# A change to a kernel

A Trainium2 kernel in Tile. Each change is traced through the code before it is run; then its result is given, and at the end why.

## The inputs

From the reference program:

~~~python
D_MODEL = 1024
BATCH = 1
SEQ = 512
DEPTH = 1
GRID_W = 64
CTX_LEN = 256
N_FOURIER_GROUPS = 4
FOURIER_GROUP_W = 128
FOURIER_W = N_FOURIER_GROUPS * FOURIER_GROUP_W
N_HEADS = 8
QK_NOPE = 64
QK_ROPE = 32
HEAD_QK = QK_NOPE + QK_ROPE
V_DIM = 64
Q_LORA = 256
KV_LORA = 128
MLA_W = N_HEADS * V_DIM
N_BRANCH = 2
D_FF = 4 * D_MODEL
D_IN = FOURIER_W + Q_LORA + KV_LORA + QK_ROPE + N_BRANCH * D_MODEL
ROPE_THETA = 10000.0
Q_BLOCK = 128
EPS = 1e-6
D_MIX = D_MODEL
D_CONV = D_MIX // 2
D_MLSTM = D_MIX - D_CONV
N_HEADS_2 = 4
HEAD_DIM = D_MLSTM // N_HEADS_2
CONV_WIDTH = 31
QK_CONV_WIDTH = 4
CHUNK = 128
N_GROUPS = 4
EXPERTS_PER_GROUP = 8
N_EXPERTS = N_GROUPS * EXPERTS_PER_GROUP
TOP_K = 2
D_EXPERT = D_MODEL // 2
MOE_BLOCK = 256
F_BIAS_LO = 3.0
F_BIAS_HI = 6.0
D_IN_2 = 2 * D_CONV + 4 * D_MLSTM + 2 * N_HEADS_2
_drawn_inputs = setup_inputs
def setup_inputs(seed=0):
    out = dict(first_inputs(seed))
    for name, value in second_inputs(seed + 1).items():
        if name != "x":
            out[name + "_2"] = value
    return out
def setup_inputs(seed=0):
    import zlib
    import numpy as np
    out = dict(_drawn_inputs(seed))
    spreads = {}
    factors = {'ctx': 3.928,
     'norm1_g': 4.459,
     'b_gate': 8.0,
     'q_norm_g': 8.0,
     'kv_norm_g': 8.0,
     'q_gain': 8.0,
     'k_gain': 8.0,
     'conv_b_2': 3.221,
     'conv_ln_g_2': 4.904,
     'conv_ln_b_2': 4.77,
     'qk_conv_b_2': 5.825,
     'mlstm_norm_g_2': 3.062,
     'norm_ffn_g_2': 2.908,
     'router_group_b_2': 8.0,
     'router_expert_b_2': 5.622,
     'final_norm_g_2': 2.806}
    for name, (base, spread) in spreads.items():
        noise = np.random.default_rng([zlib.crc32(name.encode()), seed]).standard_normal(out[name].shape)
        drawn = base * np.exp(spread * noise) if base else spread * noise
        out[name] = __import__('jax').numpy.asarray(drawn.astype(out[name].dtype))
    for name, factor in factors.items():
        out[name] = (out[name] * factor).astype(out[name].dtype)
    return out
~~~

## The kernel

This version passes the check below. Parts that the changes do not touch are left out, as marked.

~~~python
import math
from contextlib import ExitStack, contextmanager
import numpy as np
import concourse.bass as bass
import concourse.tile as tile
from concourse import mybir
from concourse._compat import with_exitstack
F32 = mybir.dt.float32
F32R = mybir.dt.float32r
BF = mybir.dt.bfloat16
I32 = mybir.dt.int32
AF = mybir.ActivationFunctionType
OP = mybir.AluOpType
AX = mybir.AxisListType
PSUM = bass.MemoryType.PSUM
DRAM = bass.MemoryType.DRAM
D = 1024
S = 512
NCTX = 256
KC = D // 128
NH = 8
HQK = 96
HID = 4096
NE = 32
FIX = 3
EPS = 1e-6
# ... lines 27 to 63 left out
def _rope():
    rows = S // 64
    row = np.repeat(np.arange(rows, dtype=np.float32), 64)
# ... lines 67 to 74 left out
VEC = {}
# ... lines 76 to 82 left out
ROW = {}
# ... lines 84 to 86 left out
    ROW[_name] = (_n, _n + _w)
    _n += _w
NROW = _n
def lay_out(p):
# ... lines 91 to 107 left out
    def unit(d):
# ... lines 109 to 121 left out
        if k == "dftg":
            n = np.arange(128)[:, None]
            half = (1 - 2 * (n % 2)) / math.sqrt(S)
# ... lines 125 to 153 left out
    def put(n, b):
        lo, hi = VEC[n]
# ... lines 156 to 177 left out
    put("conv_w", a["conv_w_2"][0].reshape(31, 4, 128).transpose(2, 1, 0))
    put("qk_w", a["qk_conv_w_2"][0].reshape(4, 8, 128).transpose(2, 1, 0))
    row = np.concatenate([
# ... lines 181 to 184 left out
    def tk(t):
        return t.reshape(4, 128, 32).transpose(1, 0, 2)
    rope = np.stack([tk(cos), tk(ssin)], axis=1)
    i = np.arange(128)
    cst = np.zeros((128, 5, 128), f)
    cst[:, 0] = np.eye(128)
    cst[:, 1] = i[:, None] <= i[None, :]
    cst[:, 2] = np.where(i[:, None] > i[None, :], 1e30, 0.0)
    cst[:, 3] = i[None, :]
    cst[:, 4, 0:32] = 32 - i[:32]
    cst[:, 4, 32:36] = 4 - i[:4]
# ... lines 196 to 210 stand in the diff
    nc = tc.nc
    act, dve, pool, pe = nc.scalar, nc.vector, nc.gpsimd, nc.tensor
    dbg = dbg or {}
    guards = {}
    def opened(name, **kw):
        g = tc.tile_pool(name=name, bufs=1, reuse_waits="tile", **kw)
        p = g.__enter__()
        guards[name] = g
        return p
    def closed(*names):
        for n in names:
            guards.pop(n).__exit__(None, None, None)
    ctx.callback(lambda: closed(*reversed(list(guards))))
    cp = opened("const")
    ws = opened("wst")
    wh = opened("whl")
    banks = {"p": opened("ps", space=PSUM), "mm": 4}
# ... lines 228 to 233 stand in the diff
        if len(shape) == 3:
            t = t.rearrange("p (a b) -> p a b", a=shape[1])
        elif len(shape) == 4:
            t = t.rearrange("p (a b c) -> p a b c", a=shape[1], b=shape[2])
        return t
    def pbig(*shape):
        return shaped(banks["p"].tile([128, 1024], F32, tag="big", name="big", bufs=2), shape or (128, 1024))
    def pmm(*shape):
        return shaped(banks["p"].tile([128, 512], F32, tag="mm", name="mm", bufs=banks["mm"]), shape or (128, 512))
    def pside():
        if banks["mm"] == 4:
            return pmm()
        return banks["p"].tile([128, 512], F32, tag="side", name="side", bufs=4 - banks["mm"])
    vec = cp.tile([128, NVEC], F32, name="vec")
    cst = cp.tile([128, 5, 128], F32, name="cst")
    cv = cp.tile([128, 2, 8], F32, name="cv")
    rowa = cp.tile([128, ROW["rb"][1]], F32, name="rowa")
    ident = cst[:, 0]
    ones = cp.tile([128, 128], F32, name="ones")
    cmat = cp.tile([128, KC, 32], F32, name="cmat")
    def V(n, j=0, p=128):
        lo, hi = VEC[n]
        return vec[:p, lo + j:lo + j + 1]
    def VV(n, a=0, b=None):
        lo, hi = VEC[n]
        return vec[:, lo + a:(hi if b is None else lo + b)]
# ... lines 260 to 269 left out
    class Stream:
        WB = 3
        LA = 2
        def __init__(self):
            self.first = 1 << 30
            self.items = []
            self.tiles = {}
            self.issued = [0, 0]
            self.keep = []
# ... lines 279 to 286 left out
        def add(self, src, what=None):
            self.items.append(src)
            return len(self.items) - 1
        def slot(self, i):
# ... lines 291 to 299 stand in the diff
        def issue(self, upto, queue=nc.sync):
            if self.order is None and upto >= self.first:
                upto = min(upto, self.first + 6 * FIX - 3)
            x = int(upto >= self.first)
            while self.issued[x] <= min(upto, (self.first, len(self.items))[x] - 1):
                i = self.issued[x]
                t = self.slot(i)
                src = self.items[i]
                if type(src) is tuple:
                    n, e, h = src
                    src = {"g": egv, "u": euv, "d": edv}[n]
                    src = src[e] if e < FIX else src[bass.ds(self.nth(e), 1)].rearrange("o p n -> (o p) n")
                    src = src[:, 2048 * h:2048 * h + 2048]
                dst = t
                if len(src.shape) == 3:
                    dst = t.rearrange("p (a b) -> p a b", a=src.shape[1])
                d = queue.dma_start(dst, src)
                if x:
                    n = 6 if len(self.items) - i > 24 else 2
                    if i - n in self.loads:
                        after(d, self.loads[i - n])
                    self.loads[i] = d
                self.tiles[i] = t
                self.issued[x] += 1
        def nth(self, e):
            if e not in self.reg:
                self.reg[e] = nc.values_load(self.order[0:1, e:e + 1], engines=[mybir.EngineType.SP], min_val=0,
# ... lines 327 to 338 stand in the diff
        def prep(self, u):
            while self.prepped <= min(u, len(units) - 1):
                k = self.prepped
                if units[k][0] in ("kvb", "qb"):
# ... lines 343 to 347 left out
                act.copy(h[:, :n], w)
                eng = pool if units[k] in ON_POOL else dve
                eng.tensor_tensor(l[:, :n], w, h[:, :n].bitcast(F32), op=OP.subtract)
                self.hl[k] = (h, l)
                self.prepped += 1
        def unit(self, *d):
            assert units[self.ui] == d, (units[self.ui], d)
# ... lines 355 to 357 left out
        def held(self, h, l, *d):
            k = self.ui
            assert units[k] == d and self.prepped == k, (units[k], d)
            n = self.width(d)
            w = self.block(self.ub[k // 2])[:, (k % 2) * 1024:(k % 2) * 1024 + n]
            act.copy(h, w)
            dve.tensor_tensor(l, w, h.bitcast(F32), op=OP.subtract)
            self.prepped += 1
            self.ui += 1
    st = Stream()
    ada_ap = io["ada_w"].rearrange("(k p) n -> k p n", p=128)
    nw = io["wd"].shape[0]
    wd = io["wd"].rearrange("n p a b -> n p (a b)")
    ada0 = io["ada0"].rearrange("c p k s n -> c p (k s n)")
# ... lines 372 to 376 left out
    for i in range(2, nw):
        if i == 10:
            for part in (1, 2):
                for k in range(KC):
                    ada_blk[part, k] = st.add(ada_ap[k][:, 2048 * part - 2048:2048 * part])
# ... lines 382 to 404 stand in the diff
                eblk[n, e, h] = st.add((n, e, h))
    def mm3(o, lh, ll, rh, rl, start, stop):
        pe.matmul(o, lh, rh, start=start, stop=False)
        pe.matmul(o, lh, rl, start=False, stop=False)
        pe.matmul(o, ll, rh, start=False, stop=stop)
    def sub(o, a, h):
        dve.tensor_tensor(o, a, h.bitcast(F32), op=OP.subtract)
    NEWT = 1597463007.0
    def rsqrt(pool_, v, n, p=128):
        s = pool_.tile([128, 3, n], F32, name="nwt", tag=f"nwt{n}", bufs=2)
        y, t, w = (s[:p, i] for i in range(3))
        c = 3.0 / 8
        dve.tensor_scalar(y.bitcast(I32), v.bitcast(I32), -0.5, NEWT, op0=OP.mult, op1=OP.add)
        dve.tensor_tensor(t, y, y, op=OP.mult)
        dve.tensor_tensor(t, t, v, op=OP.mult)
        dve.scalar_tensor_tensor(w, t, -10.0 / 3, t, op0=OP.add, op1=OP.mult)
        dve.scalar_tensor_tensor(y, w, 5.0, y, op0=OP.add, op1=OP.mult)
        dve.tensor_tensor(t, y, y, op=OP.mult)
        dve.scalar_tensor_tensor(w, t, -0.5 * c ** 3, v, op0=OP.mult, op1=OP.mult)
        dve.scalar_tensor_tensor(y, w, 1.5 * c, y, op0=OP.add, op1=OP.mult)
        return y
# ... lines 426 to 428 left out
    HX = opened("hx", side="right")
    R1 = opened("r1", side="right")
    st.start = R1
# ... lines 432 to 446 left out
    pool.dma_start(rowa, bass.AP(tensor=io["row"].tensor, offset=io["row"].offset, ap=[[0, 128], [1, ROW["rb"][1]]]))
    mod = cp.tile([128, 2, 48], F32, name="mod")
    class Ada:
# ... lines 450 to 457 left out
        def finish(self, pl):
# ... lines 459 to 463 left out
            lo = 16 * self.part
# ... lines 465 to 508 left out
    def modulated(k, *parts):
        w = []
        for s in parts:
            lo, n, hH, hL = ((0, 512, hxH, hxL), (512, 256, hcH, hcL))[s]
# ... lines 513 to 544 left out
    st.LA = 0
# ... lines 546 to 614 left out
    st.LA = 2
# ... lines 616 to 851 left out
    def head_T(h):
        qT = AT.tile([HQK, 2, 512], F32R, name="qT", tag="qT", bufs=2)
        kT = AT.tile([HQK, 2, 768], F32R, name="kT", tag="kT", bufs=2)
        for dst, src, n0, n, g in ((qT, qtok, 0, 4, "qg"), (kT, ktok, 0, 4, "kg"), (kT, ktok, 4, 2, "kg")):
# ... lines 856 to 859 left out
            gv = qgs[0:HQK] if g == "qg" else V(g, 0, HQK)
# ... lines 861 to 952 left out
                    x = AT.tile([128, 512], F32, name="xk", tag="xk", bufs=2)
# ... lines 954 to 976 left out
    drain(lift("wo", attH, attL, ya))
# ... lines 978 to 990 left out
    scratch = rstd
# ... lines 992 to 1005 left out
        v = pl.tile([128, 4], F32, name="rv", tag="rv", bufs=2)
# ... lines 1007 to 1126 left out
    pool.dma_start(bv, bass.AP(tensor=io["row"].tensor, offset=io["row"].offset + ROW["bv"][0], ap=[[0, 128], [1, 512]]))
# ... lines 1128 to 1134 left out
    def conv_tasks(c):
        pacc = RC.tile([128, 512], F32, name="pacc", tag="pacc", bufs=2)
        lo = VEC["conv_w"][0] + 31 * c
# ... lines 1138 to 1159 left out
    def qk_tasks(m, xp):
        def fin(a):
# ... lines 1162 to 1185 left out
    for m in range(4):
        pa = projected("a", m)
        run(PER)
        pg = projected("g", m)
        g = LM.tile([128, 512], F32, name="sq", tag="sq", bufs=2)
        act.activation(g, pg, AF.Sigmoid, bias=V("b_in", 4 + m))
# ... lines 1192 to 1272 left out
    def head(h):
# ... lines 1274 to 1280 left out
        wo = (0, 512, 896, 1152)
# ... lines 1282 to 1352 left out
        act.activation(enm, enm, AF.Exp, scale=-1.0)
# ... lines 1354 to 1396 left out
    WE = opened("we", side="right")
    st.keep += [WE.tile([128, 2048], F32, name=f"we{i}") for i in range(7)]
    st.issue(st.first + 6)
    RE = opened("re", side="right")
    h3 = [RE.tile([128, D], F32, name=f"h3{i}") for i in range(4)]
    oh = RE.tile([128, 2, 4, 32], F32, name="oh")
    gate = RE.tile([128, 2, 4], F32, name="gate")
    pos = RE.tile([128, 2, 4], F32, name="pos")
    code = RE.tile([128, 8, 8, 32], BF, name="code")
    codef = RE.tile([128, 8, 8, FIX], BF, name="codef")
    RQ = opened("rq", side="right")
    gB = RQ.tile([128, 1024], F32, name="gB")
    nc.sync.dma_start(gB, bass.AP(tensor=io["row"].tensor, offset=io["row"].offset + ROW["ffn"][0], ap=[[0, 128], [1, D]]))
# ... lines 1410 to 1420 left out
    x3w = []
# ... lines 1422 to 1432 left out
    for m in range(KC):
        next(g)
        if m == 3:
            st.issue(st.first + 9)
# ... lines 1437 to 1443 left out
    q = RQ.tile([128, 16, 4], F32, name="q")
    big = RQ.tile([128, 4, 4, 32], F32, name="rbig")
# ... lines 1446 to 1452 left out
    v3 = RQ.tile([128, 4], F32, name="v3")
    dve.tensor_scalar(v3, psq, 1.0 / D, EPS, op0=OP.mult, op1=OP.add)
    rs3 = rsqrt(RQ, v3, 4)
    for j in range(2):
        act.copy(lgs[64 * j:64 * j + 36], pl[64 * j:64 * j + 36])
    plg = pmm(128, 4, 36)
# ... lines 1459 to 1469 stand in the diff
    es = LE.tile([128, 512], F32, name="es")
    lg = RQ.tile([128, 4, 36], F32, name="lg")
    dve.tensor_tensor(lg, plg, rs3[:, :, None].to_broadcast([128, 4, 36]), op=OP.mult)
    dve.tensor_tensor(lg, lg, rowa[:, None, ROW["rb"][0]:ROW["rb"][1]].to_broadcast([128, 4, 36]), op=OP.add)
    def first_max(o, v, m, wrow, n, test):
        s = q[:, 15]
        dve.tensor_tensor(o, v, m[:, :, None].to_broadcast([128, 4, n]), op=OP.is_ge)
        dve.tensor_tensor(o, o, wrow[:, None, :].to_broadcast([128, 4, n]), op=OP.mult)
        dve.tensor_reduce(s, o, AX.X, OP.max)
        dve.tensor_tensor(o, o, s[:, :, None].to_broadcast([128, 4, n]), op=test)
    gl = lg[:, :, 0:4]
    el = lg[:, :, 4:36]
    w32, w4, pcol = cst[:, 4, 0:32], cst[:, 4, 32:36], cst[:, 4, 36:37]
    gm, se, m1, m2, g1_, g2_ = (q[:, j] for j in range(6))
    og = RQ.tile([128, 3, 4, 4], F32, name="og")
    dve.tensor_reduce(gm, gl, AX.X, OP.max)
    first_max(og[:, 2], gl, gm, w4, 4, OP.is_lt)
    em = big[:, 0]
    dve.scalar_tensor_tensor(
        em.rearrange("p i (a b) -> p i a b", a=4), og[:, 2, :, :, None].to_broadcast([128, 4, 4, 8]), -1e30,
        el.rearrange("p i (a b) -> p i a b", a=4), op0=OP.mult, op1=OP.add)
    dve.tensor_reduce(m1, em, AX.X, OP.max)
    first_max(oh[:, 0], em, m1, w32, 32, OP.is_equal)
    dve.scalar_tensor_tensor(em, oh[:, 0], -2e30, em, op0=OP.mult, op1=OP.add)
    dve.tensor_reduce(m2, em, AX.X, OP.max)
    first_max(oh[:, 1], em, m2, w32, 32, OP.is_equal)
    ob = RQ.tile([128, 4, 32], BF, name="ob")
# ... lines 1497 to 1501 left out
    oh8 = oh.rearrange("p z i e -> p (z i) e")
# ... lines 1503 to 1505 left out
    def fill_place(c, o, n):
        pool.tensor_tensor(c[:, :, 0], o, cst[:, 4, 39:47, None].to_broadcast([128, 8, n]), op=OP.mult)
        pool.tensor_tensor(c[:, :, 1], o, pcol[:, :, None].to_broadcast([128, 8, n]), op=OP.mult)
    def fill_parts(c, o, n):
        for k in range(6):
            pool.tensor_tensor(c[:, :, 2 + k], o, part[:, k // 3, k % 3, :, None].to_broadcast([128, 8, n]), op=OP.mult)
    fill_place(codef, oh8[:, :, 0:FIX], FIX)
    for z in range(2):
        dve.tensor_tensor(big[:, 1 + z], oh[:, z], pp, op=OP.mult)
    dve.tensor_reduce(pos, big[:, 1:3], AX.X, OP.add)
    NONE = 2048
# ... lines 1517 to 1579 stand in the diff
    dve.tensor_reduce(se, og[:, 1], AX.X, OP.add)
    dve.tensor_tensor(g1_, m2, m1, op=OP.subtract)
    ahold = act.activation(g2_, g1_, AF.Exp)
# ... lines 1583 to 1585 left out
    vals = RQ.tile([128, 2, 2, 4], F32, name="vals")
    dve.tensor_copy(vals[:, 0], rs3[:, None, :].to_broadcast([128, 2, 4]))
    dve.tensor_copy(vals[:, 1], gate)
    v8 = vals.rearrange("p v z i -> p v (z i)")
    part = RE.tile([128, 2, 3, 8], BF, name="part")
    rest = RQ.tile([128, 2, 8], F32, name="rest")
    dve.tensor_copy(part[:, :, 0], v8)
    dve.tensor_tensor(rest, v8, part[:, :, 0], op=OP.subtract)
    dve.tensor_copy(part[:, :, 1], rest)
    dve.tensor_tensor(part[:, :, 2], rest, part[:, :, 1], op=OP.subtract)
# ... lines 1596 to 1603 stand in the diff
    if "oh" in dbg:
        out_dbg("gate", gate)
        out_dbg("oh", oh)
    if stop == "R":
        return
    closed("rq")
    eunits = [(n, e, h, j) for e, ns in eorder for h in range(2) for j in range(2) for n in ns]
    nu = [0]
    last_of = {}
# ... lines 1613 to 1625 stand in the diff
            q += 1
    def eunit():
        fill()
# ... lines 1629 to 1693 stand in the diff
        dve.tensor_tensor(k4[:, 0], key[0:32], id32, op=OP.mult)
        dve.tensor_reduce(kc[:, 0:1], k4[:, 0], AX.X, OP.add)
        dve.tensor_scalar(k4[:, 1], key[0:32], kc[:, 0:1], None, op0=OP.is_gt)
        dve.tensor_reduce(kc[:, 1:2], k4[:, 1], AX.X, OP.add)
        dve.tensor_scalar(k4[:, 2], id32, kc[:, 1:2], None, op0=OP.mult)
        dve.tensor_scalar(k4[:, 3], cst[0:32, 3, 0:32], kc[:, 1:2], None, op0=OP.is_equal)
# ... lines 1700 to 1703 left out
        order = RE.tile([1, 32], I32, name="order")
        dve.tensor_copy(order, prk[0:1, 32:64])
        st.order = order
        dve.tensor_tensor(ohr, oh8, prk[:, None, 0:32].to_broadcast([128, 8, 32]), op=OP.mult)
        dve.tensor_reduce(rk, ohr, AX.X, OP.add)
        dve.tensor_tensor(ohr, cst[:, 3, None, 0:32].to_broadcast([128, 8, 32]), rk[:, :, None].to_broadcast([128, 8, 32]),
# ... lines 1710 to 1725 stand in the diff
                ws_ = eunit(), eunit()
# ... lines 1727 to 1733 stand in the diff
            return
        pg, pu = pmm(), pmm()
        for kk in range(4):
            if i == 0:
                next(ranks, None)
            ws_ = eunit(), eunit()
# ... lines 1740 to 1849 stand in the diff
def kernel(**inputs):
    import concourse.bacc as _bacc
    from concourse.bass_utils import run_bass_kernel_spmd as _run
    nc = _bacc.Bacc("TRN2", target_bir_lowering=False, num_devices=1)
    arrays, io = {}, {}
    for name, a in lay_out(inputs).items():
        a = np.ascontiguousarray(a)
        arrays[f"in_{name}_dram"] = a
        io[name] = nc.dram_tensor(f"in_{name}_dram", a.shape, mybir.dt.from_np(a.dtype), kind="ExternalInput").ap()
    out = nc.dram_tensor("out_0_dram", _OUT[0], mybir.dt.from_np(np.dtype(_OUT[1])), kind="ExternalOutput").ap()
    with tile.TileContext(nc, schedule_with_timeline_sim=True) as tc:
        mixer_kernel(tc, io, out)
    r = _run(nc, [arrays], core_ids=[0])
    return r.results[0]["out_0_dram"]
~~~

## The check

Each version is built for the chip and then run in the instruction-level simulator with its race detector on. The run must end, and the outputs must be finite and agree with the reference within bounds. A version can fail by a data race, a semaphore race, a deadlock, NaN or inf, wrong values, a read of memory that it has not written, or a refusal by the build. The simulator fills memory that was never written with NaN and refuses most reads of bytes that still belong to an earlier tile. Tile gives a tile its slot at its first write; tiles of one tag take their slots in the order in which the code first writes them, while other ready work may be reordered; a deadlock over slots is found when the kernel is built. The race detector takes semaphore waits and drains, with what follows from them, as order. Queue order serves between TensorE's matmuls and transposes, except in the row-tile case below; on another engine it does not order a compute instruction's write after an earlier compute instruction's read, whatever the distance. It also counts as data races, when nothing orders them, two engines on one PSUM bank and 32-partition quadrant, reads included; two matmuls from different row tiles of one tiling mode into one bank and quadrant; and two Pool instructions in which different Q7 cores both read or both write the same 16 partitions, the cores being counted from each operand's start partition. A wait on an engine's compute instruction covers its earlier compute instructions. Most reads of SBUF or PSUM bytes last written under another tensor's name are refused, padding included.

## Change 1, to the kernel above

~~~diff
--- before.py
+++ after.py
@@ -196,15 +196,18 @@
     cst[:, 4, 36] = i
     for r in range(2):
         cst[r::32, 4, 37 + r] = 1.0
-    cst[:, 4, 39:47] = 128 * (i[:8] % 4 - 16)
+    cst[:, 4, 39:47] = 128 * (i[:8] - 16)
+    cst[:, 4, 112] = i // 32
     cst[:, 4, 48:80] = 31 - i[:32] + 1e5 * np.maximum(FIX - i[:32], 0)
+    def experts(w):
+        return w.reshape(NE, -1, 128, w.shape[-1]).transpose(0, 2, 1, 3).reshape(NE, 128, -1)
     rw = kt(np.concatenate([a["router_group_w_2"][0], a["router_expert_w_2"][0]], axis=1))
     return {
         "xT": kt(a["x"][0].T), "ctxT": kt(a["ctx"][0].T),
         "cv": np.stack([cols(a["c"][0]), cols(a["c_ctx"])], axis=1),
         "ada0": a["ada_w"][0][:, :2048].reshape(8, 128, 2, 8, 128).transpose(3, 1, 0, 2, 4),
         "ada_w": a["ada_w"][0][:, 2048:], "wd": wd, "vec": vec, "row": row, "rope": rope, "cst": cst, "rw": rw,
-        "eg": a["expert_w_gate_2"][0], "eu": a["expert_w_up_2"][0], "ed": a["expert_w_down_2"][0],
+        "eg": experts(a["expert_w_gate_2"][0]), "eu": experts(a["expert_w_up_2"][0]), "ed": experts(a["expert_w_down_2"][0]),
     }
 @with_exitstack
 def mixer_kernel(ctx: ExitStack, tc: tile.TileContext, io, out, stop=None, dbg=None):
@@ -228,6 +231,7 @@
     dp = opened("dp", space=DRAM)
     h3d = dp.tile([S, D], F32, name="h3d")
     x3d = dp.tile([S, D], F32, name="x3d")
+    y2 = nc.dram_tensor("y2", (2 * S, D), F32, kind="Internal").ap()
     def shaped(t, shape):
         n = math.prod(shape[1:])
         t = t[:shape[0], :n]
@@ -291,9 +295,7 @@
             j = i - self.first
             if i < 10 and i not in self.ub.values():
                 return self.start.tile([128, 2048], F32, tag="w0", name="w0", bufs=7)
-            if j in (13, 14):
-                return self.keep[j - 3]
-            r = (j - 2 * (j > 14)) % 13
+            r = j % 18
             if j < 0 or 6 < r < 10:
                 return ws.tile([128, 2048], F32, tag="w", name="w", bufs=self.WB)
             return self.keep[r if r < 7 else r - 3]
@@ -327,12 +329,7 @@
                                              max_val=NE - 1)
             return self.reg[e]
         def block(self, i):
-            j = i - self.first
-            if j < 0:
-                self.issue(min(i + self.WB - 1, self.first - 1))
-            else:
-                u = j + 12 - j % 2
-                self.issue(self.first + (max(u, min(j + 14 - j % 2, 29)) if len(self.keep) == 12 else min(u, 14)))
+            self.issue(min(i + self.WB - 1, self.first - 1))
             return self.tiles[i]
         def width(self, d):
             return {"kvq": 832, "qb": 768, "dftg": 258}.get(d[0], 1024)
@@ -382,23 +379,27 @@
         st.ub[i] = st.add(wd[i])
     st.first = len(st.items)
     st.issued[1] = st.first
-    egv, euv = (io[n].rearrange("e (p k) n -> e p (k n)", p=128) for n in ("eg", "eu"))
-    edv = io["ed"].rearrange("e (p k) n -> e p (k n)", p=128)
+    egv, euv, edv = io["eg"], io["eu"], io["ed"]
     eblk = {}
+    M0, Q0 = FIX + 8, FIX + 15
     def rows(e):
-        return 128 if e < FIX else min(128, 2 * S // (e - FIX + 1))
+        return 128 if e < M0 else 64 if e < Q0 else 32
     def few(e):
-        return rows(e) <= 64
-    many = [e for e in range(FIX, NE) if not few(e)]
-    less = [e for e in range(FIX, NE) if few(e)]
-    seq = list(range(FIX)) + many[:len(many) - len(less)]
-    for a, b in zip(many[len(many) - len(less):], less):
-        seq += [a, b]
-    assert sorted(seq) == list(range(NE)) and few(seq[-1])
+        return rows(e) == 64
+    def quad(e):
+        return rows(e) == 32
+    LASTS = 4
+    seq = list(range(FIX)) + [Q0]
+    for n in range(M0 - FIX):
+        seq += [Q0 + 1 + n, FIX + n]
+    n = M0 - FIX + 1 + Q0
+    mids = list(range(M0, Q0))
+    seq += mids[:3] + list(range(n, NE - LASTS)) + mids[3:] + list(range(NE - LASTS, NE))
+    assert sorted(seq) == list(range(NE))
     eorder = [(seq[0], "gu")]
-    for i in range(1, NE - 1):
+    for i in range(1, NE):
         eorder += [(seq[i], "gu"), (seq[i - 1], "d")]
-    eorder += [(seq[NE - 2], "d"), (seq[NE - 1], "gu"), (seq[NE - 1], "d")]
+    eorder += [(seq[NE - 1], "d")]
     for e, ns in eorder:
         for h in range(2):
             for n in ns:
@@ -1459,11 +1460,11 @@
     for i in range(4):
         t = slice(i * 128, i * 128 + 128)
         pe.matmul(plg[:, i], lgs[:, t], sel, start=True, stop=True)
-    closed("uh", "lm", "lx")
+    closed("uh", "lm", "lx", "whl")
     LE = opened("le")
-    st.keep += [LE.tile([128, 2048], F32, name=f"wm{i}") for i in range(3)]
+    st.keep += [LE.tile([128, 2048], F32, name=f"wm{i}") for i in range(6)]
     with tc.issue_after(x3w[-1].ins):
-        st.issue(st.first + 12)
+        st.issue(st.first + 15)
     def turned(nm, k, n):
         return LE.tile([128, k * n], F32, name=nm, tag=nm, bufs=2).rearrange("p (k n) -> p k n", k=k)
     xgT, hT = {}, {}
@@ -1517,63 +1518,83 @@
     holds = []
     key = scratch[:, 256:288]
     dve.scalar_tensor_tensor(key, pc, 32.0, cst[:, 4, 48:80], op0=OP.mult, op1=OP.add)
-    def queue_slots(b, A):
-        for z in range(2):
-            for i in range(4):
-                dve.tensor_scalar(A[:, 4 * z + i], cst[:, 3], pos[:, z, i:i + 1], -1.0 - 128 * b, op0=OP.subtract,
-                                  op1=OP.is_equal)
+    def queue_slots(b, A, at):
+        for j in range(8):
+            dve.tensor_scalar(A[:, j], cst[:, 3], at[:, j:j + 1], -1.0 - 128 * b, op0=OP.subtract, op1=OP.is_equal)
+    def parts_of(A, n):
+        return [(A[0], 0, n)] if len(A) == 1 else [(A[0], 0, Q0), (A[1], Q0, n)]
     def slots(b, keep, A, code, n):
         ps_ = pmm(128, 2, n)
-        for j in range(8):
-            pe.matmul(ps_, A[:, j], code[:, j, 0:2], start=(j == 0), stop=(j == 7))
-        ti = keep.tile([128, n], I32, name=f"idx{b}")
-        lo = scratch[:, 426:426 + n]
+        for a, lo, hi in parts_of(A, n):
+            for j in range(8):
+                pe.matmul(ps_[:, :, lo:hi], a[:, j], code[:, j, 0:2, lo:hi], start=(j == 0), stop=(j == 7))
+        ty, tx = (keep.tile([128, n], I32, name=f"id{c}{b}") for c in "yx")
+        lo, up_ = scratch[:, 424:424 + n], scratch[:, 456:456 + n]
         dve.tensor_scalar(lo, ps_[:, 1], float(NONE), None, op0=OP.add)
-        holds.append(dve.tensor_tensor(ti, lo, ps_[:, 0], op=OP.add))
-        return ti
+        dve.tensor_tensor(lo, lo, ps_[:, 0], op=OP.add)
+        dve.tensor_copy(ty, lo)
+        dve.tensor_scalar(up_, lo, S - 0.5, -float(S), op0=OP.is_ge, op1=OP.mult)
+        dve.tensor_tensor(lo, lo, up_, op=OP.add)
+        holds.append(dve.tensor_copy(tx, lo))
+        return tx, ty
     def slot_cols(b, keep, A, code, n):
         pg = pmm(128, 6, n)
-        for j in range(8):
-            pe.matmul(pg, A[:, j], code[:, j, 2:8], start=(j == 0), stop=(j == 7))
+        for a, lo, hi in parts_of(A, n):
+            for j in range(8):
+                pe.matmul(pg[:, :, lo:hi], a[:, j], code[:, j, 2:8, lo:hi], start=(j == 0), stop=(j == 7))
         sc = keep.tile([128, 2, n], F32, name=f"sc{b}")
         dve.tensor_reduce(sc, pg.rearrange("p (v c) e -> p v e c", v=2), AX.X, OP.add)
         dve.tensor_tensor(sc[:, 1], sc[:, 0], sc[:, 1], op=OP.mult)
         return sc
-    pm = RQ.tile([128, 1], F32, name="pm")
-    dve.tensor_reduce(pm, pos, AX.XY, OP.max)
-    pmt = pmm(1, 128)
-    pe.transpose(pmt, pm, ident)
-    pmx = RQ.tile([1, 1], F32, name="pmx")
-    dve.tensor_reduce(pmx, pmt, AX.X, OP.max)
-    last = RE.tile([1, 1], I32, name="last")
-    dve.tensor_copy(last, pmx)
     A0 = LE.tile([128, 8, 128], BF, name="A", tag="at")
-    queue_slots(0, A0)
-    idxf = slots("f", RE, A0, codef, FIX)
-    def half(j):
-        return st.keep[10 + j // 2][:, 1024 * (j % 2):1024 * (j % 2) + 1024]
+    pos8 = pos.rearrange("p z i -> p (z i)")
+    queue_slots(0, A0, pos8)
+    idxf, idyf = slots("f", RE, [A0], codef, FIX)
+    later = {}
+    wide = [i for i in range(NE) if not quad(seq[i])]
+    xs, ys = {}, {}
     def xg(i):
-        return h3[i % 2] if i < 6 or i % 4 > 1 else half(i % 4)
+        if i not in xs:
+            xs[i] = LE.tile([128, 256], F32, name="xq", tag="xq", bufs=4) if quad(seq[i]) else h3[wide.index(i) % 2]
+        return xs[i]
     def yt(i):
-        return h3[2 + i % 2] if i < 6 or i % 4 > 1 else half(2 + i % 4)
-    def where(e):
-        return bass.IndirectOffsetOnAxis(ap=(idxf if e < FIX else later["idx"])[0:rows(e), e:e + 1], axis=0)
+        if i not in ys:
+            ys[i] = LE.tile([128, 256], F32, name="yq", tag="yq", bufs=3) if quad(seq[i]) else h3[2 + wide.index(i) % 2]
+        return ys[i]
+    def at_rows(i, to):
+        e = seq[i]
+        t = {"x": idxf, "y": idyf}[to] if e < FIX else later[to]
+        n = 128 if quad(e) else rows(e)
+        return n, bass.IndirectOffsetOnAxis(ap=t[0:n, e:e + 1], axis=0)
+    def quarters(t):
+        return t.rearrange("t (q n) -> (t q) n", q=4)
     def gather(i):
-        e = seq[i]
-        return pool.indirect_dma_start(out=xg(i)[0:rows(e)], out_offset=None, in_=h3d, in_offset=where(e),
-                                       bounds_check=S - 1, oob_is_err=False)
+        q = quad(seq[i])
+        n, at = at_rows(i, "x")
+        return pool.indirect_dma_start(out=xg(i)[0:n], out_offset=None, in_=quarters(h3d) if q else h3d, in_offset=at,
+                                       bounds_check=(4 if q else 1) * S - 1, oob_is_err=False)
     gather(0)
     def xpose(i):
         e = seq[i]
-        x = xg(i).rearrange("p (a k) -> p a k", k=KC)
+        x = xg(i)
+        copy = act.copy if i % 2 else dve.tensor_copy
+        if quad(e):
+            t = turned("xgT", KC, 32)
+            p = pmm(128, 2, 128)
+            for j in range(2):
+                pe.transpose(p[:, j], x[:, j * 128:j * 128 + 128], ident)
+            copy(t.rearrange("p k n -> p (k n)"), p.rearrange("p j n -> p (j n)"))
+            xgT[i] = [t[:, k % 2 * 4 + k // 2] for k in range(KC)]
+            return
         n = 64 if few(e) else 128
-        t = xgT[i] = turned("xgT", KC, n)
+        t = turned("xgT", KC, n)
+        xgT[i] = [t[:, k] for k in range(KC)]
         q = 4 if i == 0 else KC
         for k in range(0, KC, q):
             p = (pmm if i == 0 else pbig)(128, q, 128)
             for j in range(q):
-                pe.transpose(p[:, j, 0:n], x[0:n, :, k + j], ident[0:n, 0:n])
-            (act.copy if i % 2 else dve.tensor_copy)(t[:, k:k + q], p[:, :, 0:n])
+                pe.transpose(p[:, j, 0:n], x[0:n, (k + j) * 128:(k + j) * 128 + 128], ident[0:n, 0:n])
+            copy(t[:, k:k + q], p[:, :, 0:n])
     second = gather(1)
     dve.tensor_tensor(og[:, 0], gl, gm[:, :, None].to_broadcast([128, 4, 4]), op=OP.subtract)
     act.activation(og[:, 1], og[:, 0], AF.Exp)
@@ -1596,8 +1617,7 @@
     with tc.issue_after(second.ins):
         fill_parts(codef, oh8[:, :, 0:FIX], FIX)
     xpose(0)
-    scf = slot_cols("f", RE, A0, codef, FIX)
-    later = {}
+    scf = slot_cols("f", RE, [A0], codef, FIX)
     frow = scratch[0:2, 0:512]
     def scol(v, e, n=128):
         return (scf if e < FIX else later["sc"])[0:n, v, e:e + 1]
@@ -1613,13 +1633,11 @@
     for k, (n, e, h, j) in enumerate(eunits):
         last_of[eblk[n, e, h] - st.first] = k
     passed = [0]
-    def before(q):
-        return q - (15 if 14 < q < 28 else 13)
     def fill():
         while passed[0] < len(last_of) and last_of[passed[0]] < nu[0] - 2:
             passed[0] += 1
         q = st.issued[1] - st.first
-        while q < len(last_of) and (q < 15 or before(q) < passed[0]):
+        while q < len(last_of) and (q < 16 or len(st.keep) == 15 and q < 18 + passed[0]):
             st.issue(st.first + q)
             if st.issued[1] - st.first == q:
                 return
@@ -1629,65 +1647,9 @@
         n, e, h, j = eunits[nu[0]]
         nu[0] += 1
         return st.tiles[eblk[n, e, h]][:, j * 1024:j * 1024 + 1024]
-    rv = nc.values_load(last, min_val=0, max_val=S)
-    with tc.If(rv > 128):
-        OV = opened("ov", side="right")
-        more = []
-        fill_place(code, oh8, 32)
-        fill_parts(code, oh8, 32)
-        for b in range(1, 4):
-            A = OV.tile([128, 8, 128], BF, name="A", tag="A", bufs=1)
-            queue_slots(b, A)
-            more += [(slots(b, OV, A, code, 32), slot_cols(b, OV, A, code, 32))]
-        x, xt = h3[2:4]
-        s = x[:, 0:512]
-        ht = OV.tile([128, 4, 128], F32, name="oht")
-        xk = x.rearrange("p (a k) -> p a k", k=KC)
-        s3 = s.rearrange("p (a k) -> p a k", k=4)
-        xt = xt.rearrange("p (k n) -> p k n", k=KC)
-        with tc.For_i(0, NE, 1) as e:
-            def piece(src, j):
-                t = OV.tile([128, 512], F32, name="ow", tag="ow", bufs=4)
-                nc.sync.dma_start(t, src[bass.ds(e, 1)].rearrange("o p n -> (o p) n")[:, j * 512:j * 512 + 512])
-                return t
-            for b in range(3):
-                ic = OV.tile([128, 1], I32, name="oic", tag="oic", bufs=1)
-                dve.tensor_copy(ic, more[b][0][:, bass.ds(e, 1)])
-                oc = OV.tile([128, 2], F32, name="occ", tag="occ", bufs=1)
-                dve.tensor_copy(oc[:, :, None], more[b][1][:, :, bass.ds(e, 1)])
-                dve.memset(x, 0.0)
-                pool.indirect_dma_start(out=x, out_offset=None, in_=h3d,
-                                        in_offset=bass.IndirectOffsetOnAxis(ap=ic[:, 0:1], axis=0),
-                                        bounds_check=S - 1, oob_is_err=False)
-                p = pbig(128, KC, 128)
-                for k in range(KC):
-                    pe.transpose(p[:, k], xk[:, :, k], ident)
-                act.copy(xt, p)
-                pg, pu = pmm(), pmm()
-                for k in range(KC):
-                    pe.matmul(pg, xt[:, k], piece(egv, k), start=(k == 0), stop=(k == KC - 1))
-                    pe.matmul(pu, xt[:, k], piece(euv, k), start=(k == 0), stop=(k == KC - 1))
-                act.activation(s, pg, AF.Silu, scale=oc[:, 0:1])
-                dve.scalar_tensor_tensor(s, pu, oc[:, 1:2], s, op0=OP.mult, op1=OP.mult)
-                p = pmm(128, 4, 128)
-                for k in range(4):
-                    pe.transpose(p[:, k], s3[:, :, k], ident)
-                act.copy(ht, p)
-                py = pbig()
-                for k in range(4):
-                    for z in range(2):
-                        n = slice(z * 512, z * 512 + 512)
-                        pe.matmul(py[:, n], ht[:, k], piece(edv, 2 * k + z), start=(k == 0), stop=(k == 3))
-                act.copy(x, py)
-                pool.indirect_dma_start(out=x3d, out_offset=bass.IndirectOffsetOnAxis(ap=ic[:, 0:1], axis=0),
-                                        in_=x, in_offset=None, bounds_check=S - 1, oob_is_err=False, compute_op=OP.add)
-        closed("ov")
-    WO = opened("wo", side="right")
-    st.keep += [WO.tile([128, 2048], F32, name=f"wm{i}") for i in range(3, 5)]
-    st.issue(st.first + 14)
     def by_count():
         k4 = scratch[0:32, 288:416].rearrange("p (a b) -> p a b", a=4)
-        kc = scratch[0:32, 424:426]
+        kc = scratch[0:32, 488:490]
         rk = scratch[:, 416:424]
         ohr = scratch[:, 0:256].rearrange("p (a b) -> p a b", a=8)
         id32 = ident[0:32, 0:32]
@@ -1710,16 +1672,49 @@
                           op=OP.is_equal)
         fill_place(code, ohr, 32)
         fill_parts(code, ohr, 32)
+        dve.tensor_scalar(beyond, rk, M0 - 0.5, 64.0, op0=OP.is_ge, op1=OP.mult)
+        dve.tensor_scalar(more_, rk, Q0 - 0.5, 32.0, op0=OP.is_ge, op1=OP.mult)
+        dve.scalar_tensor_tensor(beyond, beyond, -128.0, more_, op0=OP.add, op1=OP.add)
+        dve.tensor_tensor(beyond, beyond, pos8, op=OP.add)
+        pm = RE.tile([128, 1], F32, name="pm")
+        dve.tensor_reduce(pm, beyond, AX.X, OP.max)
+        pool.tensor_copy(A4.rearrange("p j (q r) -> p j q r", q=4), A0[:, :, None, 0:32].to_broadcast([128, 8, 4, 32]))
         yield 1
-        later["idx"] = slots(0, RE, A0, code, 32)
+        tx, ty = slots(0, RE, [A0, A4], code, 32)
+        for t in (tx, ty):
+            dve.tensor_scalar(t[:, Q0:], t[:, Q0:], 4.0, cst[:, 4, 112:113], op0=OP.mult, op1=OP.add)
+        later["x"], later["y"] = tx, ty
+        pmt = pmm(1, 128)
+        pe.transpose(pmt, pm, ident)
+        pmx = RE.tile([1, 1], F32, name="pmx")
+        dve.tensor_reduce(pmx, pmt, AX.X, OP.max)
+        dve.tensor_scalar(last, pmx, 0.0, None, op0=OP.max)
         yield 1
-        later["sc"] = slot_cols(0, RE, A0, code, 32)
+        later["sc"] = slot_cols(0, RE, [A0, A4], code, 32)
+    last = RE.tile([1, 1], I32, name="last")
+    beyond = RE.tile([128, 8], F32, name="beyond")
+    more_ = RE.tile([128, 8], F32, name="more")
+    A4 = RE.tile([128, 8, 128], BF, name="A4")
     ranks = by_count()
-    es2 = A0.rearrange("p a b -> p (a b)").bitcast(F32)[0:64]
+    es2 = LE.tile([64, 512], F32, name="es2")
     def gate_up(i):
         e = seq[i]
         s = es[0:64 if few(e) else 128]
         x = xgT[i]
+        if quad(e):
+            p = pmm()
+            for kk in range(4):
+                ws_ = eunit(), eunit()
+                for z in range(2):
+                    k = 2 * kk + z
+                    for q in range(4):
+                        n = z * 512 + q % 2 * 256
+                        pe.matmul(p[32 * q:32 * q + 32, 0:256], x[k], ws_[q // 2][:, n:n + 256], start=k == 0, stop=k == KC - 1)
+            s, t = es[0:64, 0:256], es2[:, 0:256]
+            act.activation(s, p[0:64, 0:256], AF.Silu, scale=scol(0, e, 64))
+            act.copy(t, p[64:128, 0:256])
+            dve.scalar_tensor_tensor(s, t, scol(1, e, 64), s, op0=OP.mult, op1=OP.mult)
+            return
         if few(e):
             p = pmm()
             for kk in range(4):
@@ -1727,7 +1722,7 @@
                 for z in range(2):
                     k = 2 * kk + z
                     for a, w in enumerate(ws_):
-                        pe.matmul(p[64 * a:64 * a + 64], x[:, k], w[:, z * 512:z * 512 + 512], start=k == 0, stop=k == KC - 1)
+                        pe.matmul(p[64 * a:64 * a + 64], x[k], w[:, z * 512:z * 512 + 512], start=k == 0, stop=k == KC - 1)
             act.activation(s, p[0:64], AF.Silu, scale=scol(0, e, 64))
             act.copy(es2, p[64:128])
             dve.scalar_tensor_tensor(s, es2, scol(1, e, 64), s, op0=OP.mult, op1=OP.mult)
@@ -1740,110 +1735,209 @@
             for z in range(2):
                 k = 2 * kk + z
                 for p, w in zip((pg, pu), ws_):
-                    pe.matmul(p, x[:, k], w[:, z * 512:z * 512 + 512], start=k == 0, stop=k == KC - 1)
+                    pe.matmul(p, x[k], w[:, z * 512:z * 512 + 512], start=k == 0, stop=k == KC - 1)
         act.activation(s, pg, AF.Silu, scale=scol(0, e))
         dve.scalar_tensor_tensor(s, pu, scol(1, e), s, op0=OP.mult, op1=OP.mult)
     def hidden_T(i):
+        if quad(seq[i]):
+            p = pmm(128, 2, 64)
+            for j in range(2):
+                pe.transpose(p[:, j], es[0:64, j * 128:j * 128 + 128], ident[0:64, 0:64])
+            t = turned("hT", 2, 64)
+            dve.tensor_copy(t, p)
+            hT[i] = [t[:, k % 2, 32 * (k // 2):32 * (k // 2) + 32] for k in range(4)]
+            return
         n = 64 if few(seq[i]) else 128
-        s3 = es[0:n].rearrange("p (a k) -> p a k", k=4)
         p = pmm(128, 4, 128)
         for k in range(4):
-            pe.transpose(p[:, k, 0:n], s3[:, :, k], ident[0:n, 0:n])
-        t = hT[i] = turned("hT", 4, n)
+            pe.transpose(p[:, k, 0:n], es[0:n, k * 128:k * 128 + 128], ident[0:n, 0:n])
+        t = turned("hT", 4, n)
+        hT[i] = [t[:, k] for k in range(4)]
         dve.tensor_copy(t, p[:, :, 0:n])
-    def down_few(i):
-        p, h = pmm(), hT[i]
-        for k in range(4):
-            w = eunit()
-            for z in range(2):
-                pe.matmul(p[64 * z:64 * z + 64], h[:, k], w[:, z * 512:z * 512 + 512], start=k == 0, stop=k == 3)
-        return p[0:64], p[64:128]
     def down(i):
         e = seq[i]
-        if i == NE - 4:
-            act.dma_start(frow, io["row"][0, ROW["fin"][0]:ROW["fin"][0] + D].rearrange("(z n) -> z n", z=2))
-        y = yt(i)
-        if few(e):
-            for z, p in enumerate(down_few(i)):
-                act.copy(y[0:64, z * 512:z * 512 + 512], p)
+        y, h = yt(i), hT[i]
+        if quad(e):
+            p = pmm()
+            for k in range(4):
+                w = eunit()
+                for q in range(4):
+                    pe.matmul(p[32 * q:32 * q + 32, 0:256], h[k], w[:, q * 256:q * 256 + 256], start=k == 0, stop=k == 3)
+            act.copy(y, p[:, 0:256])
+        elif few(e):
+            p = pmm()
+            for k in range(4):
+                w = eunit()
+                for z in range(2):
+                    pe.matmul(p[64 * z:64 * z + 64], h[k], w[:, z * 512:z * 512 + 512], start=k == 0, stop=k == 3)
+            for z in range(2):
+                act.copy(y[0:64, z * 512:z * 512 + 512], p[64 * z:64 * z + 64])
         else:
             py = pbig()
             for k in range(4):
                 w = eunit()
                 for z in range(2):
                     n = slice(z * 512, z * 512 + 512)
-                    pe.matmul(py[:, n], hT[i][:, k], w[:, n], start=k == 0, stop=k == 3)
+                    pe.matmul(py[:, n], h[k], w[:, n], start=k == 0, stop=k == 3)
             act.copy(y[:, 0:512], py[:, 0:512])
             dve.tensor_copy(y[:, 512:], py[:, 512:])
-        sc = pool.indirect_dma_start(out=x3d, out_offset=where(e), in_=y[0:rows(e)], in_offset=None, bounds_check=S - 1,
-                                     oob_is_err=False, compute_op=OP.add)
-        for f in scattered[-1:] or x3w[0::2]:
-            wait_for(sc, f)
-        scattered.append(sc)
+        n, at = at_rows(i, "y")
+        z = 4 if quad(e) else 1
+        scattered.append(pool.indirect_dma_start(out=quarters(y2) if z == 4 else y2, out_offset=at, in_=y[0:n], in_offset=None,
+                                                 bounds_check=2 * z * S - 1, oob_is_err=False))
+        if i >= NE - LASTS:
+            wait_for(scattered[-1], none)
     def wait_for(a, b):
         tc.add_manual_dep(a.ins, b.ins.name, mybir.DependencyInfo(mybir.DependencyClass.Sync, mybir.DependencyReason.DATA),
                           reason="rows in DRAM")
     scattered = []
-    gathered = 2
-    for i in range(NE - 1):
-        gate_up(i)
-        xpose(i + 1)
-        if i:
-            down(i - 1)
-        while gathered < min(NE, i + 4 if i < 4 else i + 6):
-            gather(gathered)
-            gathered += 1
-        hidden_T(i)
-    down(NE - 2)
-    L = NE - 1
-    eL = seq[L]
-    X = [st.slot(len(st.items) + i) for i in range(4)]
-    fB = st.slot(len(st.items) + 4)[:, 0:D]
-    halves = [slice(z * 512, z * 512 + 512) for z in range(2)]
-    p = pbig()
-    for z, n in enumerate(halves):
-        pe.matmul(p[:, n], ident[0:2, z:z + 1].to_broadcast([2, 128]), frow, start=True, stop=True)
-    act.copy(fB, p)
-    gate_up(L)
-    xr = xg(L)
-    rd = pool.indirect_dma_start(out=xr[0:rows(eL)], out_offset=None, in_=x3d, in_offset=where(eL), bounds_check=S - 1,
-                                 oob_is_err=False)
-    wait_for(rd, scattered[-1])
-    for i in range(4):
-        ld = nc.sync.dma_start(X[i][:, 0:D], x3d[i * 128:i * 128 + 128, :])
-        wait_for(ld, scattered[-1])
-    hidden_T(L)
-    py = down_few(L)
-    y = yt(L)[0:64]
-    gs = WO.tile([64, 2], F32, name="gs")
-    for z, n in enumerate(halves):
-        act.copy(y[:, n], py[z])
-        dve.tensor_tensor(y[:, n], y[:, n], xr[0:64, n], op=OP.add)
-        act.activation(xr[0:64, n], y[:, n], AF.Square, accum_out=gs[:, z:z + 1])
-    v = WO.tile([64, 1], F32, name="gv")
-    dve.tensor_tensor(v, gs[:, 0:1], gs[:, 1:2], op=OP.add)
-    dve.tensor_scalar(v, v, 1.0 / D, EPS, op0=OP.mult, op1=OP.add)
-    r = rsqrt(WO, v, 1, 64)
-    dve.scalar_tensor_tensor(xr[0:64], y, r, fB[0:64], op0=OP.mult, op1=OP.mult)
+    gate_up(0)
+    rv = nc.values_load(last, min_val=0, max_val=S)
+    with tc.If(rv > 0):
+        OV = opened("ov", side="right")
+        more = []
+        fill_place(code, oh8, 32)
+        fill_parts(code, oh8, 32)
+        for b in range(4):
+            A = OV.tile([128, 8, 128], BF, name="A", tag="A", bufs=1)
+            queue_slots(b, A, beyond)
+            more += [(*slots(b, OV, [A], code, 32), slot_cols(b, OV, [A], code, 32))]
+        x, xt = h3[2:4]
+        s = x[:, 0:512]
+        ht = OV.tile([128, 4, 128], F32, name="oht")
+        xt = xt.rearrange("p (k n) -> p k n", k=KC)
+        with tc.For_i(0, NE, 1) as e:
+            def piece(src, j):
+                t = OV.tile([128, 512], F32, name="ow", tag="ow", bufs=4)
+                nc.sync.dma_start(t, src[bass.ds(e, 1)].rearrange("o p n -> (o p) n")[:, j * 512:j * 512 + 512])
+                return t
+            for b in range(4):
+                ic = OV.tile([128, 2], I32, name="oic", tag="oic", bufs=1)
+                for z in range(2):
+                    dve.tensor_copy(ic[:, z:z + 1], more[b][z][:, bass.ds(e, 1)])
+                oc = OV.tile([128, 2], F32, name="occ", tag="occ", bufs=1)
+                dve.tensor_copy(oc[:, :, None], more[b][2][:, :, bass.ds(e, 1)])
+                dve.memset(x, 0.0)
+                pool.indirect_dma_start(out=x, out_offset=None, in_=h3d,
+                                        in_offset=bass.IndirectOffsetOnAxis(ap=ic[:, 0:1], axis=0),
+                                        bounds_check=S - 1, oob_is_err=False)
+                p = pbig(128, KC, 128)
+                for k in range(KC):
+                    pe.transpose(p[:, k], x[:, k * 128:k * 128 + 128], ident)
+                act.copy(xt, p)
+                pg, pu = pmm(), pmm()
+                for k in range(KC):
+                    pe.matmul(pg, xt[:, k], piece(egv, k), start=(k == 0), stop=(k == KC - 1))
+                    pe.matmul(pu, xt[:, k], piece(euv, k), start=(k == 0), stop=(k == KC - 1))
+                act.activation(s, pg, AF.Silu, scale=oc[:, 0:1])
+                dve.scalar_tensor_tensor(s, pu, oc[:, 1:2], s, op0=OP.mult, op1=OP.mult)
+                p = pmm(128, 4, 128)
+                for k in range(4):
+                    pe.transpose(p[:, k], s[:, k * 128:k * 128 + 128], ident)
+                act.copy(ht, p)
+                py = pbig()
+                for k in range(4):
+                    for z in range(2):
+                        n = slice(z * 512, z * 512 + 512)
+                        pe.matmul(py[:, n], ht[:, k], piece(edv, 2 * k + z), start=(k == 0), stop=(k == 3))
+                act.copy(x, py)
+                pool.indirect_dma_start(out=y2, out_offset=bass.IndirectOffsetOnAxis(ap=ic[:, 1:2], axis=0),
+                                        in_=x, in_offset=None, bounds_check=2 * S - 1, oob_is_err=False)
+        closed("ov")
+    WO = opened("wo", side="right")
+    st.keep += [WO.tile([128, 2048], F32, name=f"wm{i}") for i in range(6, 8)]
+    fB = RE.tile([128, D], F32, name="fB")
+    N0 = NE - LASTS
+    stores = []
     fs = WO.tile([128, 4], F32, name="fs")
     v = WO.tile([128, 4], F32, name="fv")
-    stores = []
-    for a in range(0, 4, 2):
+    X, Y = [], []
+    def last_idx():
+        f = RE.tile([128, 4], F32, name="lf")
+        ids = RE.tile([128, 3], I32, name="li")
+        for n in range(LASTS):
+            r = slice(32 * n, 32 * n + 32)
+            e = seq[N0 + n]
+            dve.tensor_copy(f[r, 1:2], later["y"][r, e:e + 1])
+        dve.tensor_tensor(f[:, 1:2], f[:, 1:2], cst[:, 4, 112:113], op=OP.subtract)
+        dve.tensor_scalar(f[:, 1:2], f[:, 1:2], 0.25, None, op0=OP.mult)
+        dve.tensor_scalar(f[:, 3:4], f[:, 1:2], S - 0.5, -float(S), op0=OP.is_ge, op1=OP.mult)
+        dve.tensor_tensor(f[:, 0:1], f[:, 1:2], f[:, 3:4], op=OP.add)
+        dve.scalar_tensor_tensor(f[:, 2:3], f[:, 3:4], float(S), f[:, 0:1], op0=OP.add, op1=OP.add)
+        dve.tensor_copy(ids, f[:, 0:3])
+        return ids
+    def rows_of(t, c, o, n):
+        return pool.indirect_dma_start(out=o, out_offset=None, in_=t, in_offset=bass.IndirectOffsetOnAxis(ap=ids[:, c:c + 1], axis=0),
+                                       bounds_check=n - 1, oob_is_err=False)
+    def final_loads(a):
         for i in range(a, a + 2):
-            x, o = X[i][:, 0:D], X[i][:, D:]
+            X.append(st.slot(len(st.items) + 2 * i))
+            Y.append(st.slot(len(st.items) + 2 * i + 1))
+            r = slice(i * 128, i * 128 + 128)
+            nc.sync.dma_start(X[i][:, 0:D], x3d[r])
+            for z, o in enumerate((X[i][:, D:], Y[i][:, 0:D])):
+                ld = nc.sync.dma_start(o, y2[z * S + i * 128:z * S + i * 128 + 128])
+                for f in scattered[:N0] + [none]:
+                    wait_for(ld, f)
+    def final_rows(a):
+        for i in range(a, a + 2):
+            x, y, o = X[i][:, 0:D], X[i][:, D:], Y[i][:, D:]
+            dve.tensor_tensor(x, x, y, op=OP.add)
+            dve.tensor_tensor(x, x, Y[i][:, 0:D], op=OP.add)
             act.activation(o, x, AF.Square, accum_out=fs[:, i:i + 1])
         dve.tensor_scalar(v[:, a:a + 2], fs[:, a:a + 2], 1.0 / D, EPS, op0=OP.mult, op1=OP.add)
         r = rsqrt(WO, v[:, a:a + 2], 2)
         for i in range(a, a + 2):
-            x, o = X[i][:, 0:D], X[i][:, D:]
-            pool.tensor_tensor(x, x, fB, op=OP.mult)
-            if i % 2:
-                act.activation(o, x, AF.Copy, scale=r[:, i - a:i - a + 1])
-            else:
-                dve.tensor_scalar(o, x, r[:, i - a:i - a + 1], None, op0=OP.mult)
+            x, o = X[i][:, 0:D], Y[i][:, D:]
+            dve.scalar_tensor_tensor(o, x, r[:, i - a:i - a + 1], fB, op0=OP.mult, op1=OP.mult)
             stores.append(nc.sync.dma_start(out[0, i * 128:i * 128 + 128, :], o))
-    sc = pool.indirect_dma_start(out=out[0], out_offset=where(eL), in_=xr[0:rows(eL)], in_offset=None, bounds_check=S - 1,
-                                 oob_is_err=False)
+    gathered = 2
+    for i in range(NE):
+        if i:
+            gate_up(i)
+        if i + 1 < NE:
+            xpose(i + 1)
+        if i:
+            down(i - 1)
+        hidden_T(i)
+        while gathered < NE and gathered <= i + 4 and (quad(seq[gathered]) or wide[wide.index(gathered) - 2] <= i + 1):
+            gather(gathered)
+            gathered += 1
+        if i == 6:
+            act.dma_start(frow, io["row"][0, ROW["fin"][0]:ROW["fin"][0] + D].rearrange("(z n) -> z n", z=2))
+            ids = last_idx()
+            pool.memset(fB, 0.0)
+            none = pool.indirect_dma_start(out=y2, out_offset=bass.IndirectOffsetOnAxis(ap=ids[:, 1:2], axis=0), in_=fB,
+                                           in_offset=None, bounds_check=2 * S - 1, oob_is_err=False)
+        if i == 8:
+            p = pbig()
+            for z in range(2):
+                pe.matmul(p[:, z * 512:z * 512 + 512], ident[0:2, z:z + 1].to_broadcast([2, 128]), frow, start=True, stop=True)
+            act.copy(fB, p)
+        if i >= NE - 3 and i < NE - 1:
+            a = 2 * (i - NE + 3)
+            assert last_of[len(last_of) - 18 + 2 * a + 3] < nu[0]
+            final_loads(a)
+        if i == NE - 2:
+            lx, ly, lz = h3[0:3]
+            rows_of(x3d, 0, lx, S)
+        if i == NE - 1:
+            final_rows(0)
+    down(NE - 1)
+    final_rows(2)
+    for c, o in ((1, ly), (2, lz)):
+        g = rows_of(y2, c, o, 2 * S)
+        for f in scattered:
+            wait_for(g, f)
+    dve.tensor_tensor(lx, lx, ly, op=OP.add)
+    dve.tensor_tensor(lx, lx, lz, op=OP.add)
+    gs = WO.tile([128, 2], F32, name="gs")
+    act.activation(ly, lx, AF.Square, accum_out=gs[:, 0:1])
+    dve.tensor_scalar(gs[:, 1:2], gs[:, 0:1], 1.0 / D, EPS, op0=OP.mult, op1=OP.add)
+    r = rsqrt(WO, gs[:, 1:2], 1)
+    dve.scalar_tensor_tensor(lz, lx, r, fB, op0=OP.mult, op1=OP.mult)
+    sc = pool.indirect_dma_start(out=out[0], out_offset=bass.IndirectOffsetOnAxis(ap=ids[:, 0:1], axis=0), in_=lz, in_offset=None,
+                                 bounds_check=S - 1, oob_is_err=False)
     for f in stores:
         wait_for(sc, f)
 _OUT = ((1, S, D), "float32")
~~~

### Trace

1. Hunks in order.
 - `lay_out`: `cst[:, 4, 39:47]` becomes 128*(j-16) for j=0..7; column 112 becomes i//32; the expert weights are reordered k-major.
 - `y2`: a new raw DRAM tensor of 1024 x 1024.
 - `Stream.slot`/`block`: a ring of 18 slots.
 - `seq`/`eorder`: three row classes (128, 64, 32).
 - "whl" closes before LE opens; LE holds six `wm` tiles.
 - `slots` returns x and y indices; it and `slot_cols` take a list of one or two A tensors.
 - `xg`/`yt`: new LE tags `xq` (4 buffers) and `yq` (3 buffers) for 32-row experts.
 - `fill`: new ring limits.
 - The overflow `If` moves after `gate_up(0)` and scatters to `y2`.
 - `by_count` adds `A4`, `beyond`, `last`; `kc` moves to scratch 488:490.
 - `gate_up`, `hidden_T`, `down`: a quad form.
 - Tail: zero scatter `none`, `final_loads`, `final_rows`, `last_idx`, last row fix-up.

2. Index arithmetic. For a token p in column j, `ps_[:,1] + 2048 + 128*(j-16)` is 128j+p, with j=4z+i, so y = z*512+token. x subtracts 512 when y >= 511.5. An unused slot has both sums zero: y=2048, x=1536. The bounds are 1023 for y and 511 for x, so both are out of range. For a quad, `t*4 + i//32`: unused x is at least 6144, against a bound of 2047. Unused slots therefore always miss the bound, and the arithmetic closes.

3. Sequence. FIX=3, M0=11, Q0=18. `seq` = 0,1,2,18, then 19,3,20,4,...,26,10, then 11,12,13, 27, 14..17, 28..31. That is 4+16+3+1+4+4=32, with each expert once. Does `gather(1)` need `later` before it exists? seq[1]=1 is below FIX, so it uses `idxf`. At i=0 the loop gathers 2, 3 and 4, after `gate_up(0)` has stepped `ranks` four times; the printed yields need three steps. Further yields in the left-out lines would be unseen.

4. Quad layout. `quarters(h3d)` makes row 4*token+q of 256 values, and partition 32q+r holds that quarter. Transposed block j, column 32q+r, is feature 256q+128j+c; chunk k=2q+j lies at t index 4j+q, which is `k % 2 * 4 + k // 2`. In `gate_up`, q=0,1 are gate halves and 2,3 up halves. `hidden_T` puts hidden chunk k at `k % 2`, columns 32*(k//2). These agree.

5. PSUM. The four quad matmuls write partitions 32q..32q+31 of one bank with `start=k == 0` each. The Trainium skill's PSUM page clears bits per bank and quadrant, so no start clears another's bits. They are column tiles with K=128 in all, not different row tiles. In `slots`, the second range starts after the first has stopped; clearing bits leaves its data. This closes.

6. Scratch. `lo` uses 424:456 and `up_` 456:488 at n=32; `kc` is at 488:490 and `rk` at 416:424. No overlap. `last_idx` writes f column 1 for all four 32-row slices before reading it, then columns 3, 0 and 2. `beyond` is pos-128 for ranks below 11, pos-64 for 11..17 and pos-32 from 18, matching the row capacities.

7. Who writes `xq` before `xpose` reads it? The allocation is `LE.tile([128, 256], F32, name="xq", tag="xq", bufs=4) if quad(seq[i])`. The only writer is `pool.indirect_dma_start(out=xg(i)[0:n], ..., bounds_check=(4 if q else 1) * S - 1, oob_is_err=False)` with n=128. The reader is `pe.transpose(p[:, j], x[:, j * 128:j * 128 + 128], ident)`, all 128 partitions. Are out-of-range rows written? The overflow loop puts `dve.memset(x, 0.0)` before its gather, which is consistent with skipped rows. No memset of `xq` stands in `xg`, `gather` or `xpose`.

8. First trips with numbers. An expert of rank 18 with c assigned slots fills r=0..c-1 in each group of 32. With c=20, partitions 20..31, 52..63, 84..95 and 116..127 get index at least 6144 and no bytes. There are 1024 assignments over 32 experts, a mean of 32, and the experts past FIX are ordered by count, so the low ranks fall below 32 unless loads are exactly equal. The first quad is i=3, transposed at i=2; its `xq` slot is fresh. The second, i=4, takes another fresh slot; four slots exist. The last trips, i=28..31, reuse slots, whose skipped rows hold an earlier `xq` tile.

9. Could the fresh slots hold finite data legitimately? LE opens after `closed("uh", "lm", "lx", "whl")`, so those bytes are either unwritten or last written under names of closed pools. Wide experts do not meet this: their `xg` is `h3[0..1]`, tiles that the earlier code fills. The zero weights from `scol` for unused slots would make finite rubbish harmless later, but the transpose reads before any scale. The suspicion stands.

10. `y2` ordering. `final_loads(0)` runs at i=29, after `down(28)`; loads wait for `scattered[:N0] + [none]`, 28 scatters and the zero fill. They read all rows, including those that scatters 28..31 write. The printed manual waits do not order these accesses, and the later overwrite in `out` repairs values only. Whether Tile adds an order for a raw DRAM tensor through an indirect access is not shown, so this is a possible race.

11. Remaining places. `es2` is now its own [64,512] tile, and the quad `act.copy` writes 256 columns before they are read. `yq` is written across all 128 partitions. `fB` is zeroed, scattered, then overwritten by the broadcast. `lx`, `ly`, `lz` are `h3` tiles with finite old rows. Ring: slots 16 and 17 need `len(st.keep) == 15`, 7+6+2, reached when WO opens; r=7..9 go to `ws`. The SBUF total cannot be formed from the printed lines.

12. Weighing. The unfilled `xq` rows are met on every schedule once a low-rank expert has fewer than 32 slots, first at the transpose for i=3. The `y2` overlap comes only near the end and is conditional. The forecast is a refused read of bytes in `xq` that its gather never wrote; NaN is the alternative form of that fault.

Verdict before the run: it reads memory that it has not written, or goes out of bounds (chance of passing: 35 in 100).

### Result

The version passed the check. It also gave the right result on a Trainium2 chip.

## Why change 1 passed

A near version produced NaN or inf:

~~~text
NonfiniteError: y2 has 2048 nan elements, 1.5625%
~~~

From that version to this one (the hunks that bear on the fault; 4 others are left out):

~~~diff
--- before.py
+++ after.py
@@ -1784,4 +1786,6 @@
         scattered.append(pool.indirect_dma_start(out=quarters(y2) if z == 4 else y2, out_offset=at, in_=y[0:n], in_offset=None,
                                                  bounds_check=2 * z * S - 1, oob_is_err=False))
+        if i >= NE - LASTS:
+            wait_for(scattered[-1], none)
     def wait_for(a, b):
         tc.add_manual_dep(a.ins, b.ins.name, mybir.DependencyInfo(mybir.DependencyClass.Sync, mybir.DependencyReason.DATA),
@@ -1874,5 +1878,5 @@
             for z, o in enumerate((X[i][:, D:], Y[i][:, 0:D])):
                 ld = nc.sync.dma_start(o, y2[z * S + i * 128:z * S + i * 128 + 128])
-                for f in scattered[:N0]:
+                for f in scattered[:N0] + [none]:
                     wait_for(ld, f)
     def final_rows(a):
@@ -1903,4 +1907,7 @@
             act.dma_start(frow, io["row"][0, ROW["fin"][0]:ROW["fin"][0] + D].rearrange("(z n) -> z n", z=2))
             ids = last_idx()
+            pool.memset(fB, 0.0)
+            none = pool.indirect_dma_start(out=y2, out_offset=bass.IndirectOffsetOnAxis(ap=ids[:, 1:2], axis=0), in_=fB,
+                                           in_offset=None, bounds_check=2 * S - 1, oob_is_err=False)
         if i == 8:
             p = pbig()
~~~

The place most likely to break is the read of whole `y2` blocks before the last four experts have scattered. `final_loads` reads 128-row blocks but its manual waits name only `scattered[:N0] + [none]`, and N0=28. Rows owned by experts 28 to 31 may therefore have no expert result yet.

The near version waited on `scattered[:N0]` alone and had no zero scatter. Its message counts 2048 NaN, 1.5625% of 131072 elements. That is 128 rows of 1024, with two rows never written. They are likely rows of the last four experts; the message names neither block nor rows. By the check's rule, memory never written is NaN.

Here `last_idx` rebuilds those experts' row numbers: `(later["y"] - i//32) * 0.25`, 32 partitions per expert, with unused slots at 2048, past the bound of 1023. `pool.memset(fB, 0.0)` and the scatter `none` put zeros in exactly those rows, and the loads wait for it.

`wait_for(scattered[-1], none)` for `i >= NE - LASTS` stops the zeros from landing over real results. For those experts' tokens the blocks then give provisional rows only. `rows_of` rereads the affected tokens after every scatter, and `sc` overwrites them in `out` after `stores`. Rows never mix, so the zeros reach no other token.

The trace in hindsight. Steps 9 and 12 drew the wrong conclusion. Step 7 reads the lines correctly: no printed line fills the rows of `xq` that `oob_is_err=False` skips. Step 12 made of them a fault met on every schedule and forecast a refused read. Step 8's mean of 32 is over all 32 experts, and the first `FIX` stand outside the order by count, so that mean alone does not put the later ranks below 32. The run accepted that read; the printed lines do not show why. In the products of `gate_up` and `down`, each token is its own column of `x[k]` or `h[k]` and its own output row, and skipped rows are not scattered.

Step 10 stood at the deciding place. It named the "zero fill" but did not ask which rows of `y2` lacked a writer. `last_idx`, the memset of `fB` and `wait_for(scattered[-1], none)` were printed and answer that.

On its possible race, block loads against scatters 28 to 31, no printed manual wait orders the pair, but the detector reported nothing. The final overwrite protects the values.

To carry over. When a block load from DRAM is issued before its last scatters, list which rows have no writer yet; check that a placeholder write covers exactly those rows, that the load waits for it, and that the later scatters wait for it too.
